# Hybrid transformer layer: FFNs, gated linear, differential and memory attention

A Trainium2 kernel in Tile, and a series of changes to it. Each change is traced through the code, then its result is given.

Weights stream through `ws` tiles in chunks; each is split by ScalarE and VectorE into high and low F32R parts, and `gemm` multiplies them with split activations into the two-slot PSUM pool `psm`. `consume` counts chunks in `nxt[2]` and loads and splits ahead. Between chunks `side()` runs at most two steps from four first-in, first-out threads, `t_main`, `t_mem`, `t_diff` and `t_gla`, so norms, memory attention, differential attention and gated linear attention are emitted among the projections of `MIX`. `need(mark)` forces a thread forward to a marked step. Data dependences and slot reuse are ordered by the framework from the order in which the code emits the instructions.

## The inputs

The reference program's inputs, by name, type and shape:

~~~text
x_prompt: float32 [1, 256, 2048]
x_sample: float32 [1, 32, 2048]
mem_prompt: float32 [1, 256, 2048]
cache_diff_k: float32 [1, 1, 128, 4, 128]
cache_diff_v: float32 [1, 1, 128, 4, 128]
state_gla: float32 [1, 1, 4, 128, 256]
cache_mem_k: float32 [1, 1, 256, 4, 128]
cache_mem_v: float32 [1, 1, 256, 4, 128]
rel_bias_table: float32 [32, 4]
norm_ffn1: float32 [1, 2048]
w_ffn1_in: float32 [1, 2048, 11008]
w_ffn1_out: float32 [1, 5504, 2048]
norm_mix: float32 [1, 2048]
w_in: float32 [1, 2048, 5136]
w_gla_g2: float32 [1, 16, 512]
b_gla_g: float32 [1, 512]
gla_out_norm: float32 [1, 256]
diff_q_norm: float32 [1, 64]
diff_k_norm: float32 [1, 64]
diff_lambda: float32 [1, 4, 64]
diff_out_norm: float32 [1, 128]
mem_norm: float32 [1, 2048]
w_mem_kv: float32 [1, 2048, 1024]
mem_q_norm: float32 [1, 128]
mem_k_norm: float32 [1, 128]
w_o: float32 [1, 2048, 2048]
norm_ffn2: float32 [1, 2048]
w_ffn2_in: float32 [1, 2048, 11008]
w_ffn2_out: float32 [1, 5504, 2048]
norm_final: float32 [1, 2048]
~~~

## The kernel

This version passes the check below. Parts that the changes do not touch are left out, as marked.

~~~python
import math
from collections import deque
from contextlib import ExitStack
import concourse.bass as bass
import concourse.tile as tile
from concourse import mybir
from concourse.masks import make_identity
from concourse._compat import with_exitstack
F32 = mybir.dt.float32
F32R = mybir.dt.float32r
I32 = mybir.dt.int32
AF = mybir.ActivationFunctionType
ALU = mybir.AluOpType
AX = mybir.AxisListType
PSUM = bass.MemoryType.PSUM
DRAM = bass.MemoryType.DRAM
P = 128
NT = 288
D = 2048
KB = 16
NF = 43
EPS = 1e-6
NEG = -1e30
LAM0 = 0.8 - 0.6 * math.exp(-0.0)
TT = ((0, 128), (128, 128), (256, 32))
ACT_SET = "natural_log_exp_and_others"
C_GQ, C_GK, C_GV, C_GR, C_GLR, C_DQ, C_DK, C_DV, C_MQ = 0, 512, 1024, 2048, 3072, 3088, 3600, 4112, 4624
G_MEM, G_F1, G_MQ, G_MIX, G_F2, G_FIN, G_BG, G_GO, G_DO, G_DQ, G_N = 0, 16, 32, 33, 49, 65, 81, 85, 87, 88, 89
LOOK = 6
AHEAD = 2
@with_exitstack
def hybrid_step_kernel(
    ctx, tc,
    x_prompt, x_sample, mem_prompt, cache_diff_k, cache_diff_v, state_gla, cache_mem_k, cache_mem_v,
    rel_bias_table, norm_ffn1, w_ffn1_in, w_ffn1_out, norm_mix, w_in, w_gla_g2, b_gla_g, gla_out_norm,
    diff_q_norm, diff_k_norm, diff_lambda, diff_out_norm, mem_norm, w_mem_kv, mem_q_norm, mem_k_norm,
    w_o, norm_ffn2, w_ffn2_in, w_ffn2_out, norm_final, c_mats, c_onehot,
    y_prompt, y_sample, diff_k_prompt, diff_v_prompt, gla_state_prompt, mem_k_prompt, mem_v_prompt,
    diff_k_sample, diff_v_sample, gla_state_sample,
):
    nc = tc.nc
    pe, dve, act, sp = nc.tensor, nc.vector, nc.scalar, nc.sync
    def pool(name, bufs=1, **kw):
        return ctx.enter_context(tc.tile_pool(name=name, bufs=bufs, **kw))
    const = pool("const")
    wsp = pool("wsp", 5)
    wrp = pool("wrp", 3)
    c4p = pool("c4p", 6)
    sqp = pool("sqp", 2)
    smp = pool("smp", 14)
    psm = pool("psm", 2, space=PSUM)
    ps1 = pool("ps1", 2, space=PSUM)
    ps2 = pool("ps2", 1, space=PSUM)
    dram = pool("dram", 1, space=DRAM)
    def c4(name):
        return c4p.tile([P, 1024], F32, tag="c4", name=name)
    def s1(name):
        return ps1.tile([P, 512], F32, tag="s1", name=name)
    def s2(name):
        return ps2.tile([P, 2, 512], F32, tag="s2", name=name)
    def sm(name):
        return smp.tile([P, 32], F32, tag="sm", name=name)
    def sq2(name):
        return sqp.tile([P, 2, NT], F32, tag="sq", name=name)
    def mm(out, lhsT, rhs, start=True, stop=True):
        pe.matmul(out, lhsT, rhs, start=start, stop=stop)
    def tr(out, in_):
        k = in_.shape[0]
        pe.transpose(out, in_, ident[:k, :k])
    def tt(out, a, b, op):
        dve.tensor_tensor(out, a, b, op=op)
    def mul(out, a, b):
        dve.tensor_tensor(out, a, b, op=ALU.mult)
    def ts(out, a, s):
        dve.tensor_scalar(out, a, s, None, op0=ALU.mult)
    def stt(out, a, s, b, op0, op1):
        dve.scalar_tensor_tensor(out, a, s, b, op0=op0, op1=op1)
    def split(hi, lo, src):
        act.copy(hi, src)
        tt(lo, src, hi.bitcast(F32), ALU.subtract)
    def gscale(out, src, g):
        act.activation(out, src, AF.Copy, scale=g)
    def gsplit(hi, lo, src, g):
        gscale(hi, src, g)
        stt(lo, src, g, hi.bitcast(F32), ALU.mult, ALU.subtract)
    def exp_tables():
        act.preload_act_table_set(ACT_SET)
    chunks = []
    def add_group(w, r0, nks, cols, nc_):
        for nk in nks:
            chunks.append((w, r0, nk, cols, nc_))
            r0 += nk * P
    HALVES = ((0, 22), (22, 43))
    def kparts(n):
        return [4] * (n // 4) + ([n % 4] if n % 4 else [])
    def add_ffn(wi, wo):
        F = NF * P
# ... lines 98 to 103 left out
                    f += 2
                else:
                    add_group(wi, 0, [4] * 4, [f * P, F + f * P], 128)
                    f += 1
            for g in range(8):
                add_group(wo, a * P, kparts(b - a), [g * 256], 256)
    MIX = [(k, c, g) for k, c, n in (("gr", C_GR, 4), ("mq", C_MQ, 2), ("dq", C_DQ, 2), ("dk", C_DK, 2),
                                     ("dv", C_DV, 2), ("glr", C_GLR, 1), ("gk", C_GK, 2), ("gq", C_GQ, 2),
                                     ("gv", C_GV, 4)) for g in range(n)]
    for g in range(2):
        add_group(w_mem_kv[0], 0, [2] * 8, [g * 512], 512)
    add_ffn(w_ffn1_in[0], w_ffn1_out[0])
    for kind, c0, g in MIX:
        if kind == "glr":
            add_group(w_in[0], 0, [16], [c0], 16)
        else:
# ... lines 120 to 124 left out
    staged, halved = {}, {}
    nxt = [0, 0, 0]
    def load_chunk(i):
        w, r0, nk, cols, nc_ = chunks[i]
        t = wsp.tile([P, 1024], F32, tag="ws", name=f"ws{i}")
# ... lines 130 to 135 left out
    def split_chunk(i):
# ... lines 137 to 139 left out
        wh = wrp.tile([P, 1024], F32R, tag="wh", name=f"wh{i}")
        wl = wrp.tile([P, 1024], F32R, tag="wl", name=f"wl{i}")
        split(wh[:, :n * nk], wl[:, :n * nk], t[:, :n * nk])
        halved[i] = tuple(a[:, :nk * n].rearrange("p (k c) -> p k c", c=n) for a in (wh, wl))
    def loads_to(i):
        while nxt[0] <= min(i, len(chunks) - 1):
            load_chunk(nxt[0])
            nxt[0] += 1
    def splits_to(i):
        while nxt[1] <= min(i, len(chunks) - 1):
            split_chunk(nxt[1])
            nxt[1] += 1
    def consume():
        i = nxt[2]
        nxt[2] += 1
        loads_to(i + LOOK)
        splits_to(i + AHEAD)
        return chunks[i][2], halved.pop(i)
    class Thread:
        def __init__(self, lag):
            self.q, self.lag, self.ready = deque(), lag, 0
        def add(self, fn, mark=None, lag=None, delay=1):
            if not self.q:
                self.ready = max(self.ready, nxt[2] + delay)
            self.q.append((fn, mark, self.lag if lag is None else lag))
        def step(self):
            fn, mark, lag = self.q.popleft()
            fn()
            self.ready = nxt[2] + lag
            if mark:
                done.add(mark)
        def pipe(self, steps, n, mark=None, lags=None):
            rounds = n + max(age for st in steps for _, age in st)
            for r in range(rounds):
                for k, st in enumerate(steps):
                    todo = [(fn, r - age) for fn, age in st if 0 <= r - age < n]
                    if todo:
                        self.add(lambda todo=todo: [fn(i) for fn, i in todo], lag=lags[k] if lags else None)
            if mark:
                self.add(lambda: None, mark)
    done = set()
    t_main, t_mem, t_diff, t_gla = threads = [Thread(1), Thread(2), Thread(2), Thread(2)]
    def side(most=2):
        for t in threads:
            if most and t.q and t.ready <= nxt[2]:
                t.step()
                most -= 1
    def need(mark):
        while mark not in done:
            t = next(t for t in threads if any(x[1] == mark for x in t.q))
            t.step()
    def gemm(nchunk, xs, nblk=2):
        ps = psm.tile([P, 2, 512], F32, tag="m", name=f"m{nxt[2]}")
        k = 0
        for ci in range(nchunk):
            nk, (wh, wl) = consume()
            for part in range(2):
                for b in range(nblk):
                    cs = slice(b * P, (b + 1) * P)
                    o = ps[:, b, :NT]
                    for j in range(nk):
                        xh, xl = xs(k + j)
                        if part == 0:
                            mm(o, wh[:, j, cs], xh, ci == 0 and j == 0, False)
                            mm(o, wh[:, j, cs], xl, False, False)
                        else:
                            mm(o, wl[:, j, cs], xh, False, ci == nchunk - 1 and j == nk - 1)
            k += nk
            if ci < nchunk - 1:
                side()
        return ps
    fstack = [None]
    def open_ffn():
        st = ExitStack()
        fstack[0] = (st, st.enter_context(tc.tile_pool(name=f"h{nxt[2]}", bufs=1)),
                     st.enter_context(tc.tile_pool(name=f"ft{nxt[2]}", bufs=1)))
    def close_ffn():
        fstack[0][0].close()
    open_ffn()
    ft = fstack[0][2]
    gmem = ft.tile([16, P], F32, name="gmem")
    sp.dma_start(gmem, mem_norm.rearrange("o (r c) -> (o r) c", c=P))
    mems = []
    for j, n in enumerate((1, 3, 4, 4)):
        t = c4(f"mem{j}").rearrange("p (m c) -> p m c", c=512)
        src = mem_prompt[0, :, j * 512:(j + 1) * 512].rearrange("(m p) c -> p m c", p=P)
        if j == 0:
            sp.dma_start(t[:, :, :256], src[:, :, :256])
            loads_to(0)
            sp.dma_start(t[:, :, 256:], src[:, :, 256:])
        else:
            sp.dma_start(t, src)
        mems.append(t)
        loads_to(n)
    xtiles = {}
    def load_x(half, t):
        t0, n = TT[t]
        a = c4(f"x{half}{t}")
        src = x_prompt[0, t0:t0 + n] if t < 2 else x_sample[0]
        sp.dma_start(a[:n, :], src[:, half * 1024:(half + 1) * 1024])
        xtiles[half, t] = a
    load_x(0, 0)
    load_x(0, 1)
    garow = ft.tile([17, P], F32, name="garow")
    sp.dma_start(garow[0:16, :], norm_ffn1.rearrange("o (r c) -> (o r) c", c=P))
    sp.dma_start(garow[16:17, :], mem_q_norm)
    exp_tables()
    ident = const.tile([P, P], F32, name="ident")
    make_identity(nc, ident)
    ones = const.tile([P, P], F32, name="ones")
    dve.memset(ones, 1.0)
    x_res = const.tile([P, KB, NT], F32, name="x_res")
    uh = const.tile([P, KB, NT], F32R, name="uh")
    ul = const.tile([P, KB, NT], F32R, name="ul")
    acc = const.tile([P, 2, NT], F32, name="acc")
    G = const.tile([P, G_N], F32, name="G")
    dkc = const.tile([P, 4, P], F32, name="dkc")
    dvc = const.tile([P, 512], F32, name="dvc")
    Bx = const.tile([P, 4, 384], F32, name="Bx")
    Bs = const.tile([P, 160], F32, name="Bs")
    lam = const.tile([P, 1], F32, name="lam")
    mkn = ft.tile([P, P], F32, name="mkn")
    gdk = const.tile([P, 64], F32, name="gdk")
    mats = const.tile([P, 544], F32, name="mats")
    bones, tri, smask = mats[:, 0:128], mats[:, 128:256], mats[:, 256:544]
    bcols = bones.rearrange("p (b c) -> p b c", c=64)[:, :, 0]
    def gcol(i):
        return G[:, i:i + 1]
    def rsq(out, src, n, rows=P, scale=1.0):
        w = src.shape[1]
        v, r, t = (sm(f"rs{k}")[:rows, :w] for k in range(3))
        dve.tensor_scalar(v, src, 1.0 / n, EPS, op0=ALU.mult, op1=ALU.add)
        act.activation(r, v, AF.Ln)
        act.activation(r, r, AF.Exp, scale=-0.5)
        mul(t, v, r)
        stt(t, t, -0.5 * scale, r, ALU.mult, ALU.mult)
        stt(out, t, 1.5 * scale, r, ALU.add, ALU.mult)
    T3 = (0, 128, 160)
    def tok_sums(ps, blocks):
        for t, t0 in enumerate(T3):
            for j, b in enumerate(blocks):
                mm(ps[:, t:t + 1], b[:, t0:t0 + P], ones[:, 0:1], j == 0, j == len(blocks) - 1)
    def diags(r, d):
        d = d.rearrange("p (t c) -> p t c", c=P)
        for t in range(3):
            ts(d[:, t, :], ident, r[:, t:t + 1])
        return d
    def tok_spread(ps, diag):
        for t, t0 in enumerate(T3):
            mm(ps[:, t0:t0 + P], ones, diag[:, t, :])
    fresh = [True]
    def prep_sq(i):
        if fresh[0]:
            act.activation(acc, x_res[:, 2 * i:2 * i + 2, :], AF.Square)
            fresh[0] = False
        else:
            sq = sq2("sq")
            act.activation(sq, x_res[:, 2 * i:2 * i + 2, :], AF.Square)
            tt(acc, acc, sq, ALU.add)
    def prep_u(i, g0):
        for b in (2 * i, 2 * i + 1):
            gsplit(uh[:, b, :], ul[:, b, :], x_res[:, b, :], gcol(g0 + b))
    Rt = {}
    def later_R(name, tables=True):
        st = {}
        def a():
            if tables:
                exp_tables()
            ps = s1(f"ss_{name}")
            tok_sums(ps, [acc[:, 0, :], acc[:, 1, :]])
            st["r"] = sm(f"r_{name}")
            rsq(st["r"][:, 0:3], ps[:, 0:3], float(D))
            fresh[0] = True
            st["dg"] = diags(st["r"], sq2("dg").rearrange("p a c -> p (a c)")[:, :384])
        def b():
            ps = s1(f"sp_{name}")
            tok_spread(ps, st["dg"])
            R = const.tile([P, NT], F32, tag="R", name=f"R_{name}")
            act.copy(R, ps[:, :NT])
            Rt[0] = R
        t_main.add(a, delay=2)
        t_main.add(b, f"R_{name}")
    def Rb(n):
        return Rt[0].unsqueeze(1).to_broadcast([P, n, NT])
    hp = fstack[0][1]
    mTh = hp.tile([P, 22, NT], F32R, tag="hh", name="mTh").rearrange("p a t -> p (a t)")[:, :4096]
    mTl = hp.tile([P, 22, NT], F32R, tag="hl", name="mTl").rearrange("p a t -> p (a t)")[:, :4096]
# ... lines 327 to 331 left out
    tr(pt[:, :16], gmem)
    act.copy(G[:, :16], pt[:, :16])
    def mem_piece(i):
        j, q = divmod(i, 2)
        pv = s1(f"mt{i}").rearrange("p (k m) -> p k m", m=256)
        for k in range(2):
            for m in range(2):
                tr(pv[:, k, m * P:(m + 1) * P], mems[j][:, m, (2 * q + k) * P:(2 * q + k + 1) * P])
        for k in range(2):
            kb = 2 * i + k
            gsplit(mTh[:, kb, :], mTl[:, kb, :], pv[:, k, :], gcol(G_MEM + kb))
    def mem_squares(j):
        for m in range(2):
            act.activation(mems[j][:, m, :], mems[j][:, m, :], AF.Square, accum_out=mss[:, 4 * m + j:4 * m + j + 1])
    def gains_a():
        pt = s1("gT")
        tr(pt[:, :17], garow)
        act.copy(G[:, 16:33], pt[:, :17])
    def x_step(i):
        half, o = divmod(i, 4)
        ps = s2(f"xt{i}")
        for b in range(2):
            for t, (t0, n) in enumerate(TT):
                c = (2 * o + b) * P
                tr(ps[:, b, t0:t0 + n], xtiles[half, t][:n, c:c + P])
        act.copy(x_res[:, 2 * i:2 * i + 2, :], ps[:, :, :NT])
        prep_u(i, G_F1)
        prep_sq(i)
    mkT_p, mv_p = {}, {}
    def mem_group(g):
        ps = psm.tile([P, 2, 512], F32, tag="m", name=f"mm{g}")
        if g == 0:
            mem_piece(0)
            splits_to(0)
            mem_piece(1)
            splits_to(1)
        for ci in range(8):
            nk, (wh, wl) = consume()
            for part in range(2):
                for m in range(2):
                    ms = slice(m * P, (m + 1) * P)
                    for j in range(nk):
                        k = 2 * ci + j
                        if part == 0:
                            mm(ps[:, m, :], mTh[:, k, ms], wh[:, j, :], k == 0, False)
                            mm(ps[:, m, :], mTl[:, k, ms], wh[:, j, :], False, False)
                        else:
                            mm(ps[:, m, :], mTh[:, k, ms], wl[:, j, :], False, k == 15)
            if g == 0:
                if ci < 6:
                    mem_piece(ci + 2)
                if ci % 2 == 0:
                    mem_squares(ci // 2)
                for c, h, t in ((0, 0, 2), (2, 1, 0), (4, 1, 1), (6, 1, 2)):
                    if c == ci:
                        load_x(h, t)
                if ci == 5:
                    t_main.add(gains_a)
                    for i in range(8):
                        t_main.add(lambda i=i: x_step(i), f"x{i}")
            if ci < 7:
                side()
        return ps
    def view(name):
        return c4(name).rearrange("p (m c) -> p m c", c=512)
    psk = mem_group(0)
    km = ft.tile([P, 2, 512], F32, tag="km", name="km")
    ks = sm("ks")
    km8 = km.rearrange("p m (h d) -> p (m h) d", d=P)
    def km_0():
        sp.dma_start(mkn, mem_k_norm.partition_broadcast(P))
        dve.reduce_sum(mrs[:, 0:2], mss[:, 0:8].rearrange("p (m j) -> p m j", j=4), axis=AX.X)
        rsq(mrs[:, 2:4], mrs[:, 0:2], float(D))
        for m in range(2):
            ts(km[:, m, :], psk[:, m, :], mrs[:, 2 + m:3 + m])
    def km_a():
        s = ft.tile([P, 2, 512], F32, tag="kq", name="kq")
        act.activation(s, km, AF.Square)
        dve.reduce_sum(ks[:, 0:8], s.rearrange("p m (h d) -> p (m h) d", d=P), axis=AX.X)
        rsq(ks[:, 8:16], ks[:, 0:8], 128.0)
    def km_b():
        for j in range(8):
            stt(km8[:, j, :], km8[:, j, :], ks[:, 8 + j:9 + j], mkn, ALU.mult, ALU.mult)
        sp.dma_start(mem_k_prompt[0, 0].rearrange("(m p) h d -> p m (h d)", p=P), km)
    def km_c():
        mkT_p[0] = c4("mkT_p").rearrange("p (h m) -> p h m", m=256)
        for g in range(2):
            pv = s1(f"mkt{g}").rearrange("p (h m) -> p h m", m=256)
            for h in range(2):
                for m in range(2):
                    tr(pv[:, h, m * P:(m + 1) * P], km8[:, 4 * m + 2 * g + h, :])
            gscale(mkT_p[0][:, 2 * g:2 * g + 2, :], pv, gcol(G_MQ))
    side()
    psv = mem_group(1)
    mv_p = view("mv_p")
    def mv_0():
        for m in range(2):
            ts(mv_p[:, m, :], psv[:, m, :], mrs[:, 2 + m:3 + m])
    def mv_1():
        sp.dma_start(mem_v_prompt[0, 0].rearrange("(m p) h d -> p m (h d)", p=P), mv_p)
    need("x7")
    km_0()
    mv_0()
    for f in (km_a, km_b, km_c, mv_1):
        t_mem.add(f)
    later_R("ffn1", tables=False)
    side()
    S = {}
    def lam_a():
        ld = S["ld"] = sq2("ld").rearrange("p a c -> p (a c)")[:, :256]
        sp.dma_start(ld, diff_lambda[0].rearrange("a d -> (a d)").unsqueeze(0).partition_broadcast(P))
        sp.dma_start(gdk, diff_k_norm.partition_broadcast(P))
        sp.dma_start(mats, c_mats[:, 128:672])
    def lam_b():
# ... lines 446 to 448 left out
        lt = S["lt"] = sm("lt")
        dve.reduce_sum(lt[:, 0:2], pr, axis=AX.X)
        act.activation(lt[:, 2:4], lt[:, 0:2], AF.Exp)
        stt(lam, lt[:, 2:3], LAM0, lt[:, 3:4], ALU.add, ALU.subtract)
    def gains_b():
        a = S["grow"] = c4("grow")[:, :P]
        for r, n, src in ((G_MIX, 16, norm_mix), (G_F2, 16, norm_ffn2), (G_FIN, 16, norm_final), (G_BG, 4, b_gla_g),
                          (G_GO, 2, gla_out_norm), (G_DO, 1, diff_out_norm)):
# ... lines 457 to 465 left out
    def mks_a():
        S["mks"] = view("mks")
        sp.dma_start(S["mks"], cache_mem_k[0, 0].rearrange("(m p) h d -> p m (h d)", p=P))
        S["mv_s"] = view("mv_s")
        sp.dma_start(S["mv_s"], cache_mem_v[0, 0].rearrange("(m p) h d -> p m (h d)", p=P))
# ... lines 471 to 478 left out
    def dks_a():
        S["dks"] = c4("dks")
        sp.dma_start(S["dks"][:, :512], cache_diff_k[0, 0].rearrange("p h d -> p (h d)"))
        sp.dma_start(dvc, cache_diff_v[0, 0].rearrange("p h d -> p (h d)"))
    def dks_b():
        pt_ = s1("dkst")
        for h in range(4):
            tr(pt_[:, h * P:(h + 1) * P], S["dks"][:, h * P:(h + 1) * P])
        gscale(dkc.rearrange("p h k -> p (h k)"), pt_, gcol(G_DQ))
    bias_d = dram.tile([4, 384], F32, name="bias_d")
# ... lines 489 to 498 left out
    def bias_c():
        sp.dma_start(bias_d, S["oh"][:4, 400:784])
    def bias_d_():
        a = S["hank"] = c4("hank").rearrange("p (h c) -> p h c", c=256)
        sp.dma_start(a, bass.AP(bias_d.tensor, bias_d.offset, [[1, P], [384, 4], [1, 256]]))
# ... lines 504 to 508 left out
    def bias_f():
        for h in range(4):
            sp.dma_start(Bs[32 * h:32 * h + 32, :], Bx[0:32, h, 128:288])
    def bias_g():
        dve.memset(Bx[0:64, :, 320:384], NEG)
        dve.tensor_copy(Bx[:, :, 0:128], Bx[:, :, 256:384])
    def wg2_a():
        S["wg2"] = c4("wg2")[:16, :512]
        sp.dma_start(S["wg2"], w_gla_g2[0])
    def s0_a():
        a = S["s0"] = c4("s0_s").rearrange("p (h e) -> p h e", e=256)
        sp.dma_start(a, state_gla[0, 0].rearrange("h d e -> d h e"))
# ... lines 521 to 525 left out
    def ffn(tag, mark, g_next, final=False):
        hp, fp = fstack[0][1], fstack[0][2]
        def ft(nm, bufs):
            return fp.tile([P, 2, NT], F32, tag=nm, bufs=bufs, name=f"{nm}_{tag}")
        def u(k):
            return uh[:, k, :], ul[:, k, :]
        for half, (a, b) in enumerate(HALVES):
            hh = hp.tile([P, 22, NT], F32R, tag="hh", name=f"hh{tag}{half}")
            hl = hp.tile([P, 22, NT], F32R, tag="hl", name=f"hl{tag}{half}")
            f = a
            while f < b:
                pair = f + 1 < b
                n = 2 if pair else 1
                ps = gemm(4, u)
                need(mark)
                gs = ft("gs", 1)[:, :n]
                sg = ft("sg", 2)[:, :n]
                mul(gs, ps[:, :n, :NT], Rb(n))
                act.activation(gs, gs, AF.Silu)
                mul(sg, gs, Rb(n))
                if pair:
                    side()
                    ps = gemm(4, u)
                    up = ps[:, :2, :NT]
                else:
                    up = ps[:, 1:2, :NT]
                hm = ft("hm", 1)[:, :n]
                mul(hm, up, sg)
                split(hh[:, f - a:f - a + n, :], hl[:, f - a:f - a + n, :], hm)
                f += n
                if f == NF:
                    exp_tables()
                side()
            for g in range(8):
                ps = gemm(len(kparts(b - a)), lambda k: (hh[:, k, :], hl[:, k, :]))
                xs = x_res[:, 2 * g:2 * g + 2, :]
                if final and half == 1 and g == 7:
                    sq = sq2("sql")
                    last_sq.append(sq)
                    for j in range(2):
                        stt(xs[:, j, :], ps[:, j, :NT], 0.5, xs[:, j, :], ALU.mult, ALU.add)
                        act.activation(sq[:, j, :], xs[:, j, :], AF.Square)
                else:
                    stt(xs, ps[:, :, :NT], 0.5, xs, ALU.mult, ALU.add)
                if half == 1:
                    if final:
                        final_pair(g)
                    else:
                        prep_u(g, g_next)
                        prep_sq(g)
                side()
    ffn("a", "R_ffn1", G_MIX)
    need("prep")
    close_ffn()
    mstack = ExitStack()
    t4p = mstack.enter_context(tc.tile_pool(name="t4p", bufs=8))
    mxp = mstack.enter_context(tc.tile_pool(name="mxp", bufs=1))
    tlp = mstack.enter_context(tc.tile_pool(name="tlp", bufs=2))
    ttp = mstack.enter_context(tc.tile_pool(name="ttp", bufs=3))
    def t4(name, dt=F32):
        return t4p.tile([P, 4, NT], dt, tag="t4", name=name)
    def tL(name):
        return tlp.tile([P, 768], F32, tag="tL", name=name)
    def tT(name):
        return ttp.tile([P, 512], F32, tag="tT", name=name)
    cdh = mxp.tile([P, 8, NT], F32R, name="cdh")
    cdl = mxp.tile([P, 8, NT], F32R, name="cdl")
    aTs = [mxp.tile([P, NT], F32, name=f"aT{i}") for i in range(2)]
    for a in aTs:
        dve.memset(a, 0.0)
    dec = mxp.tile([P, 4, 5], F32, name="dec")
    junk = mxp.tile([P, P], F32, name="junk")
    glr = mxp.tile([16, NT], F32, name="glr")
    rsm = mxp.tile([P, 9], F32, name="rsm")
    rsd = mxp.tile([P, 18], F32, name="rsd")
    osum = mxp.tile([P, 18], F32, name="osum")
    M = {}
    MS = 128 ** -0.5
    def head_sums(thread, key, rhs, n, w, out, scale):
        st = {}
        def a(g):
            if g == 0:
                st["sq"] = {}
            sq = st["sq"][g] = sq2("hsq")
            act.activation(sq, M[key][:, 2 * g:2 * g + 2, :], AF.Square)
        def b():
            ps = s1(f"hs_{key}")
            for g in range(2):
                for j in range(2):
                    h = 2 * g + j
                    for t in range(2):
                        c = (t * 4 + h) * w
                        mm(ps[:, c:c + w], st["sq"][g][:, j, t * P:(t + 1) * P], rhs)
                    mm(ps[32 * h:32 * h + 32, 8 * w:9 * w], st["sq"][g][:, j, 256:288], rhs)
            rsq(out, ps[:, 0:9 * w], n, scale=scale)
        thread.add(lambda: (a(0), a(1)))
        thread.add(b)
# ... lines 623 to 676 left out
    DS = 64 ** -0.5
# ... lines 678 to 701 left out
    def dv_a(t):
        t0, n = TT[t]
        if t == 0:
            M["dvt"] = mxp.tile([P, 3, 512], F32, tag="tk", name="dvt")
        ps = s1("dvt")
        for h in range(4):
            tr(ps[:n, h * P:(h + 1) * P], M["dv"][:, h, t0:t0 + n])
        act.copy(M["dvt"][:n, t, :], ps[:n, :])
    def dv_out():
        sp.dma_start(diff_v_prompt[0, 0].rearrange("(t p) h d -> p t (h d)", p=P), M["dvt"][:, 0:2, :])
        sp.dma_start(diff_v_sample[0, 0].rearrange("p h d -> p (h d)"), M["dvt"][:32, 2, :])
    SEG_P, SEG_S = ((0, 128), (128, 384)), ((0, 160),)
# ... lines 714 to 727 left out
    def diff_s(i):
        st = M["diff", i]
        ps = st["s"]
        L = st["L"] = tL("dL")[:, :768 if i < 4 else 320].rearrange("p (c k) -> p c k", c=2)
# ... lines 732 to 775 left out
    def diff_c(i):
# ... lines 777 to 779 left out
        if i == 0:
            M["od"] = t4("od").rearrange("p a t -> p (a t)").rearrange("p (j d) -> p j d", d=P)
        od = M["od"]
        if i < 4:
            cs = slice(i * P, (i + 1) * P)
            mm(ps[:, 0, :], aT[:, 0:128], dvt[:, 0, cs])
            mm(ps[:, 1, :], aT[:, 128:256], dvt[:, 0, cs], True, False)
            mm(ps[:, 1, :], aT[:, 256:384], dvt[:, 1, cs], False, True)
            js = (i, 4 + i)
        else:
            for h in range(4):
                cs = slice(h * P, (h + 1) * P)
                o = slice(32 * h, 32 * h + 32)
                mm(ps[o, 0, :], aT[:, o], dvc[:, cs], True, False)
                mm(ps[o, 0, :], aT[:32, 128 + 32 * h:160 + 32 * h], dvt[:32, 2, cs], False, True)
            js = (8,)
        for t, j in enumerate(js):
            dve.tensor_copy(od[:, j, :], ps[:, t, :])
            act.activation(junk, od[:, j, :], AF.Square, accum_out=osum[:, j:j + 1])
    def od_a():
        od = M["od"]
        rsq(osum[:, 9:18], osum[:, 0:9], 128.0)
        mul(od, od, osum[:, 9:18].unsqueeze(2).to_broadcast([P, 9, P]))
    def od_b(g):
        od = M["od"]
        ps = s1("odt")
        if g < 2:
            for j in range(2):
                for t in range(2):
                    tr(ps[:, (2 * j + t) * P:(2 * j + t + 1) * P], od[:, 4 * t + 2 * g + j, :])
            hs = slice(2 * g, 2 * g + 2)
            gsplit(cdh[:, hs, 0:256], cdl[:, hs, 0:256], ps.rearrange("p (h q) -> p h q", q=256), gcol(G_DO))
        else:
            tr(ps[:, :P], od[:, 8, :])
            gsplit(cdh[:, 0:4, 256:288], cdl[:, 0:4, 256:288], ps[:, :P].rearrange("p (h q) -> p h q", q=32),
                   gcol(G_DO))
# ... lines 816 to 830 left out
    def gla_g2():
        s, gb = M["S"], M["GB"]
        act.activation(s, s, AF.Ln, bias=1.0)
        stt(gb, gb, 0.0, s, ALU.min, ALU.subtract)
# ... lines 835 to 839 left out
    def gla_g4():
        gb = M["GB"]
        dve.tensor_copy(dec[:, :, 0:4], gb[:, :, 0:256].rearrange("p h (c t) -> p h c t", t=64)[:, :, :, 63])
        dve.tensor_copy(dec[:, :, 4:5], gb[:, :, 287:288])
    def gla_k1(g):
        s = M["S"][:, 2 * g:2 * g + 2, :]
        e = M["E3", g] = sq2("E3")
        for h in range(2):
            b = s[:, h, 0:256].rearrange("p (c t) -> p c t", t=64)
            tt(e[:, h, 0:256].rearrange("p (c t) -> p c t", t=64),
               b[:, :, 63:64].to_broadcast([P, 4, 64]), b, ALU.subtract)
        tt(e[:, :, 256:288], s[:, :, 287:288].to_broadcast([P, 2, 32]), s[:, :, 256:288], ALU.subtract)
        act.activation(e, e, AF.Exp, scale=1.0 / 16.0)
        act.activation(s, s, AF.Exp, scale=-1.0 / 16.0)
    def gla_k2(g):
        s, k = M["S"][:, 2 * g:2 * g + 2, :], M["gk"][:, 2 * g:2 * g + 2, :]
        mul(s, s, k)
        mul(k, k, M.pop(("E3", g)))
    def gla_kdt(t):
        t0, n = TT[t]
        if t == 0:
            M["kdt"] = mxp.tile([P, 3, 512], F32, tag="tk", name="kdt")
        ps = s1("kdt")
        for h in range(4):
            tr(ps[:n, h * P:(h + 1) * P], M["gk"][:, h, t0:t0 + n])
        act.copy(M["kdt"][:n, t, :], ps[:n, :])
    def gla_v(h):
        raw = M.pop(("gv", h))
        hs = slice(h * 256, (h + 1) * 256)
        ps = s1("gvt")
        for t in range(2):
            for b in range(2):
                tr(ps[:, t * 256 + b * P:t * 256 + (b + 1) * P], raw[:, b, t * P:(t + 1) * P])
        for t in range(2):
            act.copy(M["gvt"][t][:, hs], ps[:, t * 256:(t + 1) * 256])
        ps = s1("gvts")
        for b in range(2):
            tr(ps[:32, b * P:(b + 1) * P], raw[:, b, 256:288])
        act.copy(M["gvt"][2][:32, hs], ps[:32, :256])
    def gla_A(h):
        ke, qe = M["S"], M["GB"]
        ps = s1("gA")
        for t, (t0, n) in enumerate(TT):
            mm(ps[:n, t0:t0 + n], ke[:, h, t0:t0 + n], qe[:, h, t0:t0 + n])
        aT = aTs[h % 2]
        for t in range(2):
            ts_ = slice(t * P, (t + 1) * P)
            dve.copy_predicated(aT[:, ts_], tri.bitcast(I32), ps[:, ts_])
        dve.copy_predicated(aT[:32, 256:288], tri[:32, 0:32].bitcast(I32), ps[:32, 256:288])
        kdt, gvt = M["kdt"], M["gvt"]
        pe_ = s1("gKe")
        for c in (0, 2):
            mm(pe_[:, 128 * c:128 * c + 256], kdt[0:64, c // 2, h * P:(h + 1) * P],
               gvt[c // 2][0:64, h * 256:(h + 1) * 256])
        st = M["st", h] = c4("st").rearrange("p (c e) -> p c e", e=256)
        act.copy(st[:, 0, :], pe_[:, 0:256])
        act.copy(st[:, 2, :], pe_[:, 256:512])
# ... lines 897 to 910 left out
    def gla_C(h):
# ... lines 912 to 916 left out
        for b in range(2):
            vs = slice(h * 256 + b * P, h * 256 + (b + 1) * P)
            es = slice(b * P, (b + 1) * P)
            mm(ps[:, b, 0:128], gvt[0][:, vs], aT[:, 0:128], True, False)
            mm(ps[:, b, 64:128], st[:, 0, es], qe[:, h, 64:128], False, True)
# ... lines 922 to 926 left out
        if h % 2 == 0:
            M["O", h // 2] = t4("O")
        O = M["O", h // 2][:, 2 * (h % 2):2 * (h % 2) + 2, :]
        dve.tensor_copy(O, ps[:, :, :NT])
        sq = M["gsq", h] = sq2("gsq")
        act.activation(sq, O, AF.Square)
    def gla_D(h):
        sq = M.pop(("gsq", h))
        ps = s1("gn")
        tok_sums(ps, [sq[:, 0, :], sq[:, 1, :]])
        O = M["O", h // 2][:, 2 * (h % 2):2 * (h % 2) + 2, :]
        mul(O, O, M["sgr"][h // 2][:, 2 * (h % 2):2 * (h % 2) + 2, :])
        r = sm("gr")
        rsq(r[:, 0:3], ps[:, 0:3], 256.0)
        M["gdg", h] = diags(r, tT("gdg")[:, :384])
# ... lines 942 to 954 left out
    def u(k):
        return uh[:, k, :], ul[:, k, :]
    for kind, c0, g in MIX:
        if kind == "glr":
            ps = psm.tile([P, 2, 512], F32, tag="m", name="mglr")
            nk, (wh, wl) = consume()
            for j in range(nk):
# ... lines 962 to 964 left out
                mm(o, wl[:, j, :], uh[:, j, :], False, j == nk - 1)
            mul(glr, ps[:16, 0, :NT], Rt[0][:16, :])
            for f in (lambda: gla_z(0), lambda: gla_z(1), gla_g1, gla_g2):
                t_gla.add(f)
            t_gla.add(gla_g3, "E1")
            t_gla.add(gla_g4)
            side()
            continue
        ps = gemm(4, u)
        need("R_mix")
        pv = ps[:, :, :NT]
        if kind in ("mq", "dq", "dk", "dv", "gk"):
            if g == 0:
                M[kind] = t4(kind)
            mul(M[kind][:, 2 * g:2 * g + 2, :], pv, Rb(2))
        if kind == "gr":
            if g % 2 == 0:
                M.setdefault("sgr", []).append(t4("sgr"))
            raw = M["sgr"][g // 2][:, 2 * (g % 2):2 * (g % 2) + 2, :]
            mul(raw, pv, Rb(2))
            act.activation(raw, raw, AF.Silu)
            if g == 3:
                exp_tables()
        elif kind == "gk" and g == 1:
            for j in range(2):
                t_gla.add(lambda j=j: gla_k1(j))
                t_gla.add(lambda j=j: gla_k2(j), lag=1)
        elif kind == "mq" and g == 1:
            head_sums(t_mem, "mq", ones[:, 0:1], 128.0, 1, rsm, MS)
            t_mem.pipe([[(mem_a, 0), (mem_c, 2), (mem_b, 1), (mem_e, 0)], [(mem_n, 0)]], 5, "mem", lags=(1, 2))
        elif kind == "dq" and g == 1:
            head_sums(t_diff, "dq", bcols, 64.0, 2, rsd, DS)
        elif kind == "dk" and g == 1:
            t_diff.pipe([[(dk_b, 1), (dk_a, 0)]], 3)
        elif kind == "dv" and g == 1:
            for t in range(3):
                t_diff.add(lambda t=t: dv_a(t), lag=1)
            t_diff.pipe([[(diff_a, 0), (diff_c, 2), (diff_b, 1), (diff_s, 0)], [(diff_e, 0)], [(diff_n, 0)]], 5,
                        lags=(1, 1, 1))
            t_diff.add(dv_out, lag=1)
            t_diff.add(od_a)
            for k in range(3):
                t_diff.add(lambda k=k: od_b(k), "diff" if k == 2 else None, lag=1)
        elif kind == "gq":
            need("E1")
            raw = sq2("gqraw")
            mul(raw, pv, Rb(2))
            qe = M["GB"][:, 2 * g:2 * g + 2, :]
            stt(qe, raw, 128 ** -0.5, qe, ALU.mult, ALU.mult)
        elif kind == "gv":
            if g == 0:
                need("mem")
                need("diff")
                M["gvt"] = [c4(f"gvt{t}") for t in range(3)]
                for t in range(3):
                    t_gla.add(lambda t=t: gla_kdt(t), lag=1)
            raw = M["gv", g] = sq2("gvraw")
            mul(raw, pv, Rb(2))
            t_gla.add(lambda g=g: gla_v(g), lag=1)
            def f1(g=g):
                gla_A(g)
                if g:
                    gla_D(g - 1)
            def f2(g=g):
                if g:
                    gla_E(g - 1)
                gla_B(g)
            t_gla.add(f1, lag=1)
            t_gla.add(f2, lag=1)
            t_gla.add(lambda g=g: gla_C(g), lag=1)
            if g == 3:
                t_gla.add(lambda: gla_D(3), delay=2)
                t_gla.add(lambda: gla_E(3), "gla")
        side()
    for half in range(2):
        if half == 1:
            need("gla")
        for g in range(8):
            if half == 0:
                ps = gemm(2, lambda k: (cdh[:, k, :], cdl[:, k, :]))
            else:
                ps = gemm(2, lambda k: tuple(a[:, k % 4, :] for a in M["cat", k // 4]))
            xs = x_res[:, 2 * g:2 * g + 2, :]
            tt(xs, xs, ps[:, :, :NT], ALU.add)
            if half == 1:
                prep_u(g, G_F2)
                prep_sq(g)
            side()
    mstack.close()
    later_R("ffn2", tables=False)
    open_ffn()
    Y = {}
    last_sq = []
    def final_pair(g):
        if not Y:
            for t in range(3):
                for hf in range(2):
                    Y[t, hf] = c4(f"y{t}{hf}")
        xp = x_res[:, 2 * g:2 * g + 2, :]
        xg = fstack[0][2].tile([P, 2, NT], F32, tag="sg", bufs=2, name="xg")
        for b in range(2):
            ts(xg[:, b, :], xp[:, b, :], gcol(G_FIN + 2 * g + b))
        if g < 7:
            prep_sq(g)
        hf, c0 = divmod(g * 256, 1024)
        def f():
            ps = s1("yt")
            for t in range(2):
                for b in range(2):
                    tr(ps[:, t * 256 + b * P:t * 256 + (b + 1) * P], xg[:, b, t * P:(t + 1) * P])
            for t in range(2):
                act.copy(Y[t, hf][:, c0:c0 + 256], ps[:, t * 256:(t + 1) * 256])
            ps = s1("yts")
            for b in range(2):
                tr(ps[:, b * P:(b + 1) * P], xg[:, b, 160:288])
            act.copy(Y[2, hf][96:128, c0:c0 + 256], ps[96:128, :256])
        t_main.add(f, f"y{g}", delay=2)
        if g == 6:
            def f7():
                ps = s1("yss0")
                tok_sums(ps, [acc[:, 0, :], acc[:, 1, :]])
                act.copy(yr[:, 4:7], ps[:, 0:3])
            t_main.add(f7)
    yr = sm("yr")
    ffn("b", "R_ffn2", None, final=True)
    ps = s1("yss")
    for j in range(2):
        for t, t0 in enumerate(T3):
            mm(ps[:, 4 * j + t:4 * j + t + 1], last_sq[0][:, j, t0:t0 + P], ones[:, 0:1])
    tt(yr[:, 8:11], ps[:, 0:3], yr[:, 4:7], ALU.add)
    tt(yr[:, 8:11], ps[:, 4:7], yr[:, 8:11], ALU.add)
    rsq(yr[:, 0:3], yr[:, 8:11], float(D))
    need("y7")
    for k, (hf, t) in enumerate(((0, 0), (0, 1), (0, 2), (1, 2), (1, 0), (1, 1))):
        rows = slice(0, P) if t < 2 else slice(96, P)
        y = Y[t, hf][rows, :]
        if k % 2 == 0:
            ts(y, y, yr[rows, t:t + 1])
        else:
            gscale(y, y, yr[rows, t:t + 1])
        dst = y_prompt[0, t * P:(t + 1) * P] if t < 2 else y_sample[0]
        sp.dma_start(dst[:, hf * 1024:(hf + 1) * 1024], y)
    close_ffn()
_INS = ['x_prompt', 'x_sample', 'mem_prompt', 'cache_diff_k', 'cache_diff_v', 'state_gla', 'cache_mem_k',
        'cache_mem_v', 'rel_bias_table', 'norm_ffn1', 'w_ffn1_in', 'w_ffn1_out', 'norm_mix', 'w_in', 'w_gla_g2',
        'b_gla_g', 'gla_out_norm', 'diff_q_norm', 'diff_k_norm', 'diff_lambda', 'diff_out_norm', 'mem_norm',
        'w_mem_kv', 'mem_q_norm', 'mem_k_norm', 'w_o', 'norm_ffn2', 'w_ffn2_in', 'w_ffn2_out', 'norm_final']
_OUTS = [(1, 256, 2048), (1, 32, 2048), (1, 1, 256, 4, 128), (1, 1, 256, 4, 128), (1, 1, 4, 128, 256),
         (1, 1, 256, 4, 128), (1, 1, 256, 4, 128), (1, 1, 32, 4, 128), (1, 1, 32, 4, 128), (1, 1, 4, 128, 256)]
def _bucket(rel):
    n = abs(rel)
    b = n
    if n >= 8:
        b = 8 + sum(n >= e for e in (12, 16, 23, 32, 46, 64, 91))
    return b + (16 if rel > 0 else 0)
def _consts():
    import numpy as _np
# ... lines 1122 to 1134 left out
def kernel(**inputs):
# ... lines 1136 to 1143 left out
    for name, a in given + list(zip(("c_mats", "c_onehot"), _consts())):
        arrays[f"in_{name}_dram"] = a
        args.append(nc.dram_tensor(f"in_{name}_dram", a.shape, _mybir.dt.from_np(a.dtype), kind="ExternalInput").ap())
    for i, shape in enumerate(_OUTS):
        args.append(nc.dram_tensor(f"out_{i}_dram", shape, _mybir.dt.float32, kind="ExternalOutput").ap())
# ... lines 1149 to 1154 left out
~~~

## The check

Each version is built for the chip and then run in the instruction-level simulator with its race detector on. The run must end, and the outputs must be finite and agree with the reference within bounds. A version can fail by a data race (a PSUM bank conflict among them), a semaphore race, a deadlock, NaN or inf, wrong values, a read of memory that it has not written, or a refusal by the build. The simulator fills memory that was never written with NaN and refuses most reads of bytes that still belong to an earlier tile. Tile gives a tile its slot at its first write; tiles of one tag take their slots in the order in which the code first writes them, while other ready work may be reordered; a deadlock over slots is found when the kernel is built.

## Change 1, to the kernel above

This one passes the check and is taken as given; a later change starts from it.

~~~diff
--- before.py
+++ after.py
@@ -968,6 +968,7 @@
                 t_gla.add(f)
             t_gla.add(gla_g3, "E1")
             t_gla.add(gla_g4)
+            t_gla.add(lambda: gla_k1(0))
             side()
             continue
         ps = gemm(4, u)
@@ -986,9 +987,9 @@
             if g == 3:
                 exp_tables()
         elif kind == "gk" and g == 1:
-            for j in range(2):
-                t_gla.add(lambda j=j: gla_k1(j))
-                t_gla.add(lambda j=j: gla_k2(j), lag=1)
+            t_gla.add(lambda: gla_k2(0), lag=1)
+            t_gla.add(lambda: gla_k1(1))
+            t_gla.add(lambda: gla_k2(1))
         elif kind == "mq" and g == 1:
             head_sums(t_mem, "mq", ones[:, 0:1], 128.0, 1, rsm, MS)
             t_mem.pipe([[(mem_a, 0), (mem_c, 2), (mem_b, 1), (mem_e, 0)], [(mem_n, 0)]], 5, "mem", lags=(1, 2))
~~~

## Change 2, to the kernel above

~~~diff
--- before.py
+++ after.py
@@ -107,8 +107,8 @@
                     f += 1
             for g in range(8):
                 add_group(wo, a * P, kparts(b - a), [g * 256], 256)
-    MIX = [(k, c, g) for k, c, n in (("gr", C_GR, 4), ("mq", C_MQ, 2), ("dq", C_DQ, 2), ("dk", C_DK, 2),
-                                     ("dv", C_DV, 2), ("glr", C_GLR, 1), ("gk", C_GK, 2), ("gq", C_GQ, 2),
+    MIX = [(k, c, g) for k, c, n in (("gr", C_GR, 4), ("glr", C_GLR, 1), ("dq", C_DQ, 2), ("dk", C_DK, 2),
+                                     ("dv", C_DV, 2), ("mq", C_MQ, 2), ("gk", C_GK, 2), ("gq", C_GQ, 2),
                                      ("gv", C_GV, 4)) for g in range(n)]
     for g in range(2):
         add_group(w_mem_kv[0], 0, [2] * 8, [g * 512], 512)
@@ -968,6 +968,7 @@
                 t_gla.add(f)
             t_gla.add(gla_g3, "E1")
             t_gla.add(gla_g4)
+            t_gla.add(lambda: gla_k1(0))
             side()
             continue
         ps = gemm(4, u)
~~~

The change swaps glr and mq in MIX and queues gla_k1(0) after gla_g4 in the glr branch, leaving the loop at the second gk group as it was. Two things are to be checked: whether a t4 slot is free for M["gk"] when its first write comes, and whether each half of M["S"] goes through the in-place exponential of gla_k1 exactly once before gla_k2 reads it.

Let X be the chunk count after glr. The dq, dk, dv and mq groups take 32 chunks, so `M["gk"]` is first written at X+36. The diff steps are queued at X+24: `dv_a` ends at X+27, and `diff_c(0)` writes `od` at X+34 into the slot that dv left. The fourth and fifth diff passes and the whole mem pipe are not yet emitted. Two sgr tiles, S, GB, dq, dk, mq and `od` are live: eight of eight.

The gk tile is the ninth. S, GB and sgr are last read in the gla steps, which need gk through `gla_k2`. The others are freed only by diff and mem steps emitted later. The product is a VectorE instruction, and the Trainium skill's PSUM page calls that queue strict FIFO; every later `diff_c`'s `dve.tensor_copy` and every later split's `tt(lo, ...)` stand behind it. No slot returns.

The second place is a fault too. The loop still adds `gla_k1(0)`, so heads 0 and 1 of S take the exponential twice. That needs a run, and the slot deadlock stops the build first.

Verdict: it deadlocks.

Result: the version deadlocked.

~~~text
DeadlockException: Deadlock detected!
Tile gk_10927 (needed by I-10928, InstTensorTensor from kernel.py::73) is waiting for a slot of tag 't4' of pool 't4p' (bufs=8); all of that tag's slots are held by GB_9586, S_9720, dk_9970, dq_9687, mq_10569, od_10818, sgr_9125, sgr_9372.
Tile ws344_11003 (needed by I-11004, InstDMACopy from kernel.py::133) is waiting for a slot of tag 'ws' of pool 'wsp' (bufs=5); all of that tag's slots are held by ws339_10742, ws340_10782, ws341_10841, ws342_10897, ws343_10936.
Tile dsc_10975 (needed by I-10976, InstMatmult from kernel.py::66) is waiting for a slot of tag 's2' of pool 'ps2' (bufs=1); all of that tag's slots are held by msc_10966.
If the tiles on a line above must be live at the same time, raise bufs= for their tag or give some of them another tag.
[cut]
~~~

## Change 3, to the kernel above

~~~diff
--- before.py
+++ after.py
@@ -107,8 +107,8 @@
                     f += 1
             for g in range(8):
                 add_group(wo, a * P, kparts(b - a), [g * 256], 256)
-    MIX = [(k, c, g) for k, c, n in (("gr", C_GR, 4), ("mq", C_MQ, 2), ("dq", C_DQ, 2), ("dk", C_DK, 2),
-                                     ("dv", C_DV, 2), ("glr", C_GLR, 1), ("gk", C_GK, 2), ("gq", C_GQ, 2),
+    MIX = [(k, c, g) for k, c, n in (("gr", C_GR, 4), ("glr", C_GLR, 1), ("dq", C_DQ, 2), ("dk", C_DK, 2),
+                                     ("dv", C_DV, 2), ("mq", C_MQ, 2), ("gk", C_GK, 2), ("gq", C_GQ, 2),
                                      ("gv", C_GV, 4)) for g in range(n)]
     for g in range(2):
         add_group(w_mem_kv[0], 0, [2] * 8, [g * 512], 512)
~~~

The change swaps glr and mq in MIX, so the gate's steps are queued before dq, dk and dv, and the mem attention after them. Two things are to be checked: whether t4's eight slots cover M["S"] and M["GB"] together with sgr, dq, dk, dv, mq, gk and od, and whether the c4 tiles that the mem pipe reads are released before M["gvt"] needs their slots.

Let X be the chunk count after glr. `M["S"]` and `M["GB"]` now start there, beside two sgr tiles, and their last reads are in `gla_A` and `gla_C`, after gv. dq, dk, dv and mq follow: eight tiles. `dv_a` finishes with dv at X+27, and `diff_c(0)` fills that slot with `od` at X+34. The mq group ends at X+32, `head_sums` takes two steps, and the mem pipe begins only at X+37, so mq is live. dq and dk still serve the diff passes emitted from X+37 on.

`M["gk"]` is first written at X+36, the ninth tile on eight slots. S, GB and sgr wait for steps that read gk itself. dq, dk, mq and `od` wait for steps emitted after this product, whose DVE work, such as `diff_c`'s `dve.tensor_copy`, stands behind it in a queue that the Trainium skill's PSUM page calls strict FIFO. The circle is closed.

For c4, `need("mem")` drains the mem pipe before `M["gvt"]` is made, so that place is sound but is never reached.

Verdict: it deadlocks.

Result: the version deadlocked.

~~~text
DeadlockException: Deadlock detected!
Tile gk_10921 (needed by I-10922, InstTensorTensor from kernel.py::73) is waiting for a slot of tag 't4' of pool 't4p' (bufs=8); all of that tag's slots are held by GB_9586, S_9720, dk_9970, dq_9687, mq_10563, od_10812, sgr_9125, sgr_9372.
Tile ws344_10997 (needed by I-10998, InstDMACopy from kernel.py::133) is waiting for a slot of tag 'ws' of pool 'wsp' (bufs=5); all of that tag's slots are held by ws339_10736, ws340_10776, ws341_10835, ws342_10891, ws343_10930.
Tile dsc_10969 (needed by I-10970, InstMatmult from kernel.py::66) is waiting for a slot of tag 's2' of pool 'ps2' (bufs=1); all of that tag's slots are held by msc_10960.
If the tiles on a line above must be live at the same time, raise bufs= for their tag or give some of them another tag.
[cut]
~~~

## Change 4, to the kernel above

~~~diff
--- before.py
+++ after.py
@@ -107,8 +107,8 @@
                     f += 1
             for g in range(8):
                 add_group(wo, a * P, kparts(b - a), [g * 256], 256)
-    MIX = [(k, c, g) for k, c, n in (("gr", C_GR, 4), ("mq", C_MQ, 2), ("dq", C_DQ, 2), ("dk", C_DK, 2),
-                                     ("dv", C_DV, 2), ("glr", C_GLR, 1), ("gk", C_GK, 2), ("gq", C_GQ, 2),
+    MIX = [(k, c, g) for k, c, n in (("dq", C_DQ, 2), ("dk", C_DK, 2), ("mq", C_MQ, 2), ("dv", C_DV, 2),
+                                     ("gr", C_GR, 4), ("glr", C_GLR, 1), ("gk", C_GK, 2), ("gq", C_GQ, 2),
                                      ("gv", C_GV, 4)) for g in range(n)]
     for g in range(2):
         add_group(w_mem_kv[0], 0, [2] * 8, [g * 512], 512)
@@ -152,18 +152,22 @@
     def consume():
         i = nxt[2]
         nxt[2] += 1
+        splits_to(i + AHEAD)
         loads_to(i + LOOK)
-        splits_to(i + AHEAD)
         return chunks[i][2], halved.pop(i)
     class Thread:
         def __init__(self, lag):
             self.q, self.lag, self.ready = deque(), lag, 0
-        def add(self, fn, mark=None, lag=None, delay=1):
+        def add(self, fn, mark=None, lag=None, delay=1, after=None):
             if not self.q:
                 self.ready = max(self.ready, nxt[2] + delay)
-            self.q.append((fn, mark, self.lag if lag is None else lag))
+            self.q.append((fn, mark, self.lag if lag is None else lag, after))
+        def can(self):
+            return self.q and self.ready <= nxt[2] and (self.q[0][3] is None or self.q[0][3] in done)
         def step(self):
-            fn, mark, lag = self.q.popleft()
+            fn, mark, lag, after = self.q.popleft()
+            if after:
+                need(after)
             fn()
             self.ready = nxt[2] + lag
             if mark:
@@ -181,7 +185,7 @@
     t_main, t_mem, t_diff, t_gla = threads = [Thread(1), Thread(2), Thread(2), Thread(2)]
     def side(most=2):
         for t in threads:
-            if most and t.q and t.ready <= nxt[2]:
+            if most and t.can():
                 t.step()
                 most -= 1
     def need(mark):
@@ -220,7 +224,7 @@
     gmem = ft.tile([16, P], F32, name="gmem")
     sp.dma_start(gmem, mem_norm.rearrange("o (r c) -> (o r) c", c=P))
     mems = []
-    for j, n in enumerate((1, 3, 4, 4)):
+    for j, n in enumerate((1, 2, 2, 2)):
         t = c4(f"mem{j}").rearrange("p (m c) -> p m c", c=512)
         src = mem_prompt[0, :, j * 512:(j + 1) * 512].rearrange("(m p) c -> p m c", p=P)
         if j == 0:
@@ -363,8 +367,10 @@
         if g == 0:
             mem_piece(0)
             splits_to(0)
+            loads_to(3)
             mem_piece(1)
             splits_to(1)
+            loads_to(4)
         for ci in range(8):
             nk, (wh, wl) = consume()
             for part in range(2):
@@ -422,6 +428,8 @@
                     tr(pv[:, h, m * P:(m + 1) * P], km8[:, 4 * m + 2 * g + h, :])
             gscale(mkT_p[0][:, 2 * g:2 * g + 2, :], pv, gcol(G_MQ))
     side()
+    t_mem.add(km_0, delay=4)
+    t_mem.add(km_a)
     psv = mem_group(1)
     mv_p = view("mv_p")
     def mv_0():
@@ -430,9 +438,8 @@
     def mv_1():
         sp.dma_start(mem_v_prompt[0, 0].rearrange("(m p) h d -> p m (h d)", p=P), mv_p)
     need("x7")
-    km_0()
     mv_0()
-    for f in (km_a, km_b, km_c, mv_1):
+    for f in (km_b, km_c, mv_1):
         t_mem.add(f)
     later_R("ffn1", tables=False)
     side()
@@ -794,8 +801,8 @@
                 mm(ps[o, 0, :], aT[:32, 128 + 32 * h:160 + 32 * h], dvt[:32, 2, cs], False, True)
             js = (8,)
         for t, j in enumerate(js):
-            dve.tensor_copy(od[:, j, :], ps[:, t, :])
-            act.activation(junk, od[:, j, :], AF.Square, accum_out=osum[:, j:j + 1])
+            act.copy(od[:, j, :], ps[:, t, :])
+            act.activation(junk, ps[:, t, :], AF.Square, accum_out=osum[:, j:j + 1])
     def od_a():
         od = M["od"]
         rsq(osum[:, 9:18], osum[:, 0:9], 128.0)
@@ -930,6 +937,10 @@
         dve.tensor_copy(O, ps[:, :, :NT])
         sq = M["gsq", h] = sq2("gsq")
         act.activation(sq, O, AF.Square)
+    def silu_r():
+        for r in M["sgr"]:
+            act.activation(r, r, AF.Silu)
+        exp_tables()
     def gla_D(h):
         sq = M.pop(("gsq", h))
         ps = s1("gn")
@@ -982,9 +993,6 @@
                 M.setdefault("sgr", []).append(t4("sgr"))
             raw = M["sgr"][g // 2][:, 2 * (g % 2):2 * (g % 2) + 2, :]
             mul(raw, pv, Rb(2))
-            act.activation(raw, raw, AF.Silu)
-            if g == 3:
-                exp_tables()
         elif kind == "gk" and g == 1:
             for j in range(2):
                 t_gla.add(lambda j=j: gla_k1(j))
@@ -1000,7 +1008,7 @@
             for t in range(3):
                 t_diff.add(lambda t=t: dv_a(t), lag=1)
             t_diff.pipe([[(diff_a, 0), (diff_c, 2), (diff_b, 1), (diff_s, 0)], [(diff_e, 0)], [(diff_n, 0)]], 5,
-                        lags=(1, 1, 1))
+                        lags=(1, 1, 2))
             t_diff.add(dv_out, lag=1)
             t_diff.add(od_a)
             for k in range(3):
@@ -1014,13 +1022,14 @@
         elif kind == "gv":
             if g == 0:
                 need("mem")
-                need("diff")
                 M["gvt"] = [c4(f"gvt{t}") for t in range(3)]
-                for t in range(3):
-                    t_gla.add(lambda t=t: gla_kdt(t), lag=1)
             raw = M["gv", g] = sq2("gvraw")
             mul(raw, pv, Rb(2))
             t_gla.add(lambda g=g: gla_v(g), lag=1)
+            if g == 0:
+                for t in range(3):
+                    t_gla.add(lambda t=t: gla_kdt(t), lag=1, after="diff")
+                t_gla.add(silu_r, lag=0)
             def f1(g=g):
                 gla_A(g)
                 if g:
~~~

The change reorders MIX and the early loads, queues km_0 and km_a on t_mem, defers the gr Silu to silu_r, and replaces need("diff") by an after condition on gla_kdt. Two things are to be checked: whether km_0 has written mrs before mv_0 reads it, and whether od_b has written the diff blocks of cdh and cdl before the first w_o half reads them.

`km_0` is added with `delay=4` when `nxt[2]` is 8, so it is ready at 12. `mem_group(1)` calls `side()` after chunks 9 to 15. At 12, `t_main` spends one of the two steps on an `x_step`, and `t_mem` spends the other on `km_0`, which writes `mrs[:, 2:4]`; its `mss` columns came from `mem_squares` at ci 0, 2, 4 and 6 of group 0. `mv_0` is called after the group returns at 16. The write is emitted first, and the tracked dependence orders the read behind it.

Let D be the chunk count when the diff steps are queued. `dv_a` takes D+1 to D+3. Five rounds with lags 1, 1 and 2 and two more `diff` steps run from D+4 to D+25, `dv_out` at D+26, `od_a` at D+27, and `od_b` at D+29 to D+31. Only `t_mem` can step ahead of `t_diff`, since `t_main` is empty, so two steps suffice. gr, glr, gk, gq and gv supply 49 chunks before w_o, so all three `od_b` writes precede its reads. `after="diff"` also keeps `kdt` behind `dvt` in their single `tk` slot.

Verdict: it passes the check.

Result: the version passed the check.

## Change 5, on top of change 4

~~~diff
--- before.py
+++ after.py
@@ -26,8 +26,7 @@
 ACT_SET = "natural_log_exp_and_others"
 C_GQ, C_GK, C_GV, C_GR, C_GLR, C_DQ, C_DK, C_DV, C_MQ = 0, 512, 1024, 2048, 3072, 3088, 3600, 4112, 4624
 G_MEM, G_F1, G_MQ, G_MIX, G_F2, G_FIN, G_BG, G_GO, G_DO, G_DQ, G_N = 0, 16, 32, 33, 49, 65, 81, 85, 87, 88, 89
-LOOK = 6
-AHEAD = 2
+AHEAD = 3
 @with_exitstack
 def hybrid_step_kernel(
     ctx, tc,
@@ -43,8 +42,8 @@
     def pool(name, bufs=1, **kw):
         return ctx.enter_context(tc.tile_pool(name=name, bufs=bufs, **kw))
     const = pool("const")
-    wsp = pool("wsp", 5)
-    wrp = pool("wrp", 3)
+    wsp = pool("wsp", 3)
+    wrp = pool("wrp", 4)
     c4p = pool("c4p", 6)
     sqp = pool("sqp", 2)
     smp = pool("smp", 14)
@@ -152,8 +151,9 @@
     def consume():
         i = nxt[2]
         nxt[2] += 1
-        splits_to(i + AHEAD)
-        loads_to(i + LOOK)
+        a = AHEAD if i >= 6 else 2
+        splits_to(i + a)
+        loads_to(i + a + 3)
         return chunks[i][2], halved.pop(i)
     class Thread:
         def __init__(self, lag):
@@ -223,18 +223,19 @@
     ft = fstack[0][2]
     gmem = ft.tile([16, P], F32, name="gmem")
     sp.dma_start(gmem, mem_norm.rearrange("o (r c) -> (o r) c", c=P))
-    mems = []
-    for j, n in enumerate((1, 2, 2, 2)):
-        t = c4(f"mem{j}").rearrange("p (m c) -> p m c", c=512)
+    mems = {}
+    def load_mem(j, parts=1):
+        t = mems[j] = c4(f"mem{j}").rearrange("p (m c) -> p m c", c=512)
         src = mem_prompt[0, :, j * 512:(j + 1) * 512].rearrange("(m p) c -> p m c", p=P)
-        if j == 0:
-            sp.dma_start(t[:, :, :256], src[:, :, :256])
-            loads_to(0)
-            sp.dma_start(t[:, :, 256:], src[:, :, 256:])
-        else:
-            sp.dma_start(t, src)
-        mems.append(t)
-        loads_to(n)
+        n = 512 // parts
+        for k in range(parts):
+            cs = slice(k * n, (k + 1) * n)
+            sp.dma_start(t[:, :, cs], src[:, :, cs])
+            if parts > 1:
+                loads_to(k)
+    load_mem(0, 2)
+    load_mem(1)
+    loads_to(2)
     xtiles = {}
     def load_x(half, t):
         t0, n = TT[t]
@@ -242,11 +243,7 @@
         src = x_prompt[0, t0:t0 + n] if t < 2 else x_sample[0]
         sp.dma_start(a[:n, :], src[:, half * 1024:(half + 1) * 1024])
         xtiles[half, t] = a
-    load_x(0, 0)
-    load_x(0, 1)
     garow = ft.tile([17, P], F32, name="garow")
-    sp.dma_start(garow[0:16, :], norm_ffn1.rearrange("o (r c) -> (o r) c", c=P))
-    sp.dma_start(garow[16:17, :], mem_q_norm)
     exp_tables()
     ident = const.tile([P, P], F32, name="ident")
     make_identity(nc, ident)
@@ -321,7 +318,7 @@
             R = const.tile([P, NT], F32, tag="R", name=f"R_{name}")
             act.copy(R, ps[:, :NT])
             Rt[0] = R
-        t_main.add(a, delay=2)
+        t_main.add(a, lag=2)
         t_main.add(b, f"R_{name}")
     def Rb(n):
         return Rt[0].unsqueeze(1).to_broadcast([P, n, NT])
@@ -368,6 +365,7 @@
             mem_piece(0)
             splits_to(0)
             loads_to(3)
+            load_mem(2)
             mem_piece(1)
             splits_to(1)
             loads_to(4)
@@ -388,10 +386,15 @@
                     mem_piece(ci + 2)
                 if ci % 2 == 0:
                     mem_squares(ci // 2)
-                for c, h, t in ((0, 0, 2), (2, 1, 0), (4, 1, 1), (6, 1, 2)):
+                if ci == 0:
+                    load_mem(3)
+                for c, h, t in ((1, 0, 0), (2, 0, 1), (2, 0, 2), (3, 1, 0), (5, 1, 1), (6, 1, 2)):
                     if c == ci:
                         load_x(h, t)
-                if ci == 5:
+                if ci == 3:
+                    sp.dma_start(garow[0:16, :], norm_ffn1.rearrange("o (r c) -> (o r) c", c=P))
+                    sp.dma_start(garow[16:17, :], mem_q_norm)
+                if ci == 6:
                     t_main.add(gains_a)
                     for i in range(8):
                         t_main.add(lambda i=i: x_step(i), f"x{i}")
@@ -440,7 +443,7 @@
     need("x7")
     mv_0()
     for f in (km_b, km_c, mv_1):
-        t_mem.add(f)
+        t_mem.add(f, delay=6)
     later_R("ffn1", tables=False)
     side()
     S = {}
@@ -578,8 +581,8 @@
                     if final:
                         final_pair(g)
                     else:
+                        prep_sq(g)
                         prep_u(g, g_next)
-                        prep_sq(g)
                 side()
     ffn("a", "R_ffn1", G_MIX)
     need("prep")
@@ -1056,8 +1059,8 @@
             xs = x_res[:, 2 * g:2 * g + 2, :]
             tt(xs, xs, ps[:, :, :NT], ALU.add)
             if half == 1:
+                prep_sq(g)
                 prep_u(g, G_F2)
-                prep_sq(g)
             side()
     mstack.close()
     later_R("ffn2", tables=False)
@@ -1104,15 +1107,17 @@
     tt(yr[:, 8:11], ps[:, 4:7], yr[:, 8:11], ALU.add)
     rsq(yr[:, 0:3], yr[:, 8:11], float(D))
     need("y7")
-    for k, (hf, t) in enumerate(((0, 0), (0, 1), (0, 2), (1, 2), (1, 0), (1, 1))):
+    for k, (hf, t, parts) in enumerate(((0, 0, 2), (0, 1, 1), (0, 2, 1), (1, 2, 1), (1, 0, 1), (1, 1, 1))):
         rows = slice(0, P) if t < 2 else slice(96, P)
-        y = Y[t, hf][rows, :]
-        if k % 2 == 0:
-            ts(y, y, yr[rows, t:t + 1])
-        else:
-            gscale(y, y, yr[rows, t:t + 1])
         dst = y_prompt[0, t * P:(t + 1) * P] if t < 2 else y_sample[0]
-        sp.dma_start(dst[:, hf * 1024:(hf + 1) * 1024], y)
+        n = 1024 // parts
+        for c in range(0, 1024, n):
+            y = Y[t, hf][rows, c:c + n]
+            if k % 2 == 0:
+                ts(y, y, yr[rows, t:t + 1])
+            else:
+                gscale(y, y, yr[rows, t:t + 1])
+            sp.dma_start(dst[:, hf * 1024 + c:hf * 1024 + c + n], y)
     close_ffn()
 _INS = ['x_prompt', 'x_sample', 'mem_prompt', 'cache_diff_k', 'cache_diff_v', 'state_gla', 'cache_mem_k',
         'cache_mem_v', 'rel_bias_table', 'norm_ffn1', 'w_ffn1_in', 'w_ffn1_out', 'norm_mix', 'w_in', 'w_gla_g2',
~~~

The change resizes wsp to three and wrp to four, ties load distance to split distance, spreads the mem, x and garow loads over mem_group(0), and adjusts some orders, delays and output stores. Two things are to be checked: whether wsp and wrp have a slot for every chunk that consume loads or splits ahead, and whether each c4 slot has had its last mem_squares read before load_x refills it.

In `consume`, `splits_to(i + a)` precedes `loads_to(i + a + 3)`. After the split, unsplit chunks are i+a+1 to i+a+3: three `ws` tiles on three slots. The `wh` and `wl` tiles live at that point are chunks i to i+3, four on four slots, since chunk i-1's matmuls were emitted in the previous turn. At i = 6 the distance grows: chunks 8 and 9 are split, 6 to 9 are held, and 10 to 12 are loaded. At the start, chunks 0 to 2 fill `wsp`, and `loads_to(3)` and `loads_to(4)` follow the splits of 0 and 1. Memory stays at 44 KiB per partition.

The four mem tiles, `x00` at ci 1 and `x01` at ci 2 fill c4's six slots. `mem_squares` ends mem0, mem1, mem2 and mem3 at ci 0, 2, 4 and 6, each after that tile's two `mem_piece` calls. The refills are `x02` at ci 2, `x10` at ci 3, `x11` at ci 5 and `x12` at ci 6. In ci 6 the squares stand above `load_x` in the loop body, so every refill follows its slot's last read.

Verdict: it passes the check.

Result: the version passed the check.

## Change 6, on top of change 1

~~~diff
--- before.py
+++ after.py
@@ -107,8 +107,8 @@
                     f += 1
             for g in range(8):
                 add_group(wo, a * P, kparts(b - a), [g * 256], 256)
-    MIX = [(k, c, g) for k, c, n in (("gr", C_GR, 4), ("mq", C_MQ, 2), ("dq", C_DQ, 2), ("dk", C_DK, 2),
-                                     ("dv", C_DV, 2), ("glr", C_GLR, 1), ("gk", C_GK, 2), ("gq", C_GQ, 2),
+    MIX = [(k, c, g) for k, c, n in (("gr", C_GR, 4), ("glr", C_GLR, 1), ("dq", C_DQ, 2), ("dk", C_DK, 2),
+                                     ("dv", C_DV, 2), ("mq", C_MQ, 2), ("gk", C_GK, 2), ("gq", C_GQ, 2),
                                      ("gv", C_GV, 4)) for g in range(n)]
     for g in range(2):
         add_group(w_mem_kv[0], 0, [2] * 8, [g * 512], 512)
~~~

The change swaps glr and mq in MIX, so gla_k1(0), queued in the glr branch, comes several groups ahead of gla_k2(0), queued at the second gk group. Two things are to be checked: whether a t4 slot is free for M["gk"] at its first write, and whether the two sq slots suffice for the hsq pairs and other sq2 tiles written while E3 awaits gla_k2(0).

Let X be the chunk count after glr. `M["gk"]` is first written at X+36, when two sgr tiles, S, GB, dq, dk, mq and `od`, written by `diff_c(0)` at X+34, hold all eight t4 slots. That is a fault, but an earlier write already stalls.

`gla_k1(0)` is the seventh glr entry and runs at X+13, after dq's `hsq` pair. Its E3 stays until `gla_k2(0)`, queued at X+40. At X+33 `head_sums` for mq writes two `hsq` tiles: the first takes the other slot, and the second `Square` waits on ScalarE.

E3 is freed by a product with gk, whose weights, from the fourth chunk on, need `act.copy(hi, src)` behind that `Square`; the Trainium skill's PSUM page calls the ScalarE and VectorE queues strict FIFO. The first `hsq` is freed by `b`, emitted at X+35, whose `s1` tile needs one of `ps1`'s two slots behind the diff pass of X+34, whose PSUM tiles are made in lines left out. That pass empties PSUM by `dve.tensor_copy`, queued after a split's `tt(lo, ...)`, which awaits the blocked `hi`, and by `act.copy`, queued behind that `Square`. Neither slot can return.

Verdict: it deadlocks.

Result: the version deadlocked.

~~~text
DeadlockException: Deadlock detected!
Tile hsq_10774 (needed by I-10775, InstActivation from kernel.py::610) is waiting for a slot of tag 'sq' of pool 'sqp' (bufs=2); all of that tag's slots are held by E3_10003, hsq_10772.
Tile ws341_10841 (needed by I-10842, InstDMACopy from kernel.py::133) is waiting for a slot of tag 'ws' of pool 'wsp' (bufs=5); all of that tag's slots are held by ws336_10620, ws337_10656, ws338_10706, ws339_10742, ws340_10782.
Tile hs_mq_10871 (needed by I-10872, InstMatmult from kernel.py::66) is waiting for a slot of tag 's1' of pool 'ps1' (bufs=2); all of that tag's slots are held by daT_10826, do_10817.
If the tiles on a line above must be live at the same time, raise bufs= for their tag or give some of them another tag.
  line 1150, in kernel: with _tile.TileContext(nc) as tc:
~~~
